# A change to a kernel

A Trainium2 kernel in raw Bass. Each change is traced through the code before it is run; then its result is given, and at the end why.

## The inputs

From the reference program:

~~~python
D_MODEL = 1024
BATCH = 1
SEQ = 512
DEPTH = 1
NSA_HEADS = 16
NSA_KV_GROUPS = 2
NSA_HEADS_PER_GROUP = NSA_HEADS // NSA_KV_GROUPS
NSA_HEAD_DIM = 64
CMP_BLOCK = 32
CMP_STRIDE = 16
CMP_HIDDEN = 256
SLC_BLOCK = 64
SLC_TOPN = 16
WINDOW = 512
Q_BLOCK = 128
ROPE_THETA = 500000.0
ROPE_DIM = NSA_HEAD_DIM // 4
FORCED_SCORE = 1.0e4
RET_HEADS = 8
RET_KEY_DIM = 64
RET_VAL_DIM = 128
RET_CHUNK = 128
RET_ROPE_THETA = 10000.0
D_FF = 2816
EPS = 1e-6
GN_EPS = 1e-5
NEG_INF = -1e30
NSA_Q_W = NSA_HEADS * NSA_HEAD_DIM
NSA_KV_W = NSA_KV_GROUPS * NSA_HEAD_DIM
NSA_GATE_W = 3 * NSA_HEADS
RET_QK_W = RET_HEADS * RET_KEY_DIM
RET_V_W = RET_HEADS * RET_VAL_DIM
IN_WIDTHS = (NSA_Q_W, NSA_KV_W, NSA_KV_W, NSA_KV_W, NSA_KV_W, NSA_KV_W, NSA_KV_W,
             NSA_GATE_W, RET_QK_W, RET_QK_W, RET_V_W, RET_V_W, 2 * D_MODEL)
D_IN = sum(IN_WIDTHS)
CHUNK = 64
D_MIX = D_MODEL
DIFF_HEADS = 4
DIFF_QK_DIM = 64
DIFF_V_DIM = 2 * DIFF_QK_DIM
DIFF_WIDTH = DIFF_HEADS * DIFF_V_DIM
def setup_inputs(seed=0):
    out = dict(first_inputs(seed))
    for name, value in second_inputs(seed + 1).items():
        if name != "x":
            out[name + "_2"] = value
    return out
def setup_inputs(seed=0):
    import zlib
    import numpy as np
    out = dict(_drawn_inputs(seed))
    spreads = {}
    factors = {'ffn1_norm': 5.458,
     'mix_norm': 4.074,
     'cmp_pos_emb': 3.727,
     'ret_gn_gain': 8.0,
     'ffn2_norm': 7.522,
     'final_norm': 2.933,
     'rel_bias_2': 3.162,
     'ada_b_2': 4.879,
     'norm_g_2': 3.673,
     'diff_q_norm_2': 8.0,
     'diff_k_norm_2': 8.0,
     'diff_lambda_2': 5.944,
     'diff_sub_norm_2': 4.576,
     'mla_q_a_norm_2': 8.0,
     'mla_kv_a_norm_2': 8.0,
     'w_uq_2': 3.551,
     'w_uk_2': 3.914,
     'mla_q_norm_2': 8.0,
     'mla_k_norm_2': 8.0}
    for name, (base, spread) in spreads.items():
        noise = np.random.default_rng([zlib.crc32(name.encode()), seed]).standard_normal(out[name].shape)
        drawn = base * np.exp(spread * noise) if base else spread * noise
        out[name] = __import__('jax').numpy.asarray(drawn.astype(out[name].dtype))
    for name, factor in factors.items():
        out[name] = (out[name] * factor).astype(out[name].dtype)
    return out
~~~

## The kernel

This version passes the check below. Parts that the changes do not touch are left out, as marked.

~~~python
from contextlib import ExitStack
import math
import numpy as np
import concourse.bass as bass
from concourse import mybir
F32 = mybir.dt.float32
F32R = mybir.dt.float32r
BF16 = mybir.dt.bfloat16
I32 = mybir.dt.int32
ALU = mybir.AluOpType
# ... lines 11 to 16 stand in the diff
NT = S // P
FF = 2816
KF = FF // P
HALF_F = KF // 2
EPS = 1e-6
GN_EPS = 1e-5
NEG = -1e30
HEADS = 16
GROUPS = 2
DH = 64
NCMP = (S - 32) // 16 + 1
NCP = 32
NROW = 2 * NCP
RH = 8
SCALE = DH ** -0.5
MLA_SCALE = 192 ** -0.5
LAM_INIT = 0.8 - 0.6 * math.exp(-0.3 * 0)
W_Q, W_KC, W_VC, W_KS, W_VS, W_KW, W_VW, W_G = 0, 1024, 1152, 1280, 1408, 1536, 1664, 1792
W_RQ, W_RK, W_RV, W_RG, W_GM = 1840, 2352, 2864, 3888, 4912
Z_DQ, Z_DK, Z_DV, Z_CQ, Z_CKV, Z_KR, Z_G = 0, 512, 1024, 1536, 1792, 1920, 1984
STEP_BUCKET = list(range(15, -1, -1)) + list(range(17, 32))
STEP_AT = [-3.0e8, -90, -63, -45, -31, -22, -15, -11, -7, -6, -5, -4, -3, -2, -1, 0,
           1, 2, 3, 4, 5, 6, 7, 8, 12, 16, 23, 32, 46, 64, 91]
NSTEP = 32
STEPS = 12
STEP_ORDER = [0, 2, 4, 6, 1, 3, 5, 7]
C_ID, C_ONE = 0, 128
C_COSN, C_SINN, C_COSR, C_SINR = (256 + 512 * i for i in range(4))
C_SWAP, C_CAUS, C_CM01, C_CADD = (2304 + 128 * i for i in range(4))
C_PERM = C_CADD + 128
C_MISC = C_PERM + 128
C_HALF = C_MISC + 8
C_Z1, C_Z2, C_ZK = C_HALF, C_HALF + 64, C_HALF + 128
C_END = C_HALF + 256
(G_F1, G_MIX, G_F2, G_FIN, G_N2, G_GN) = (8 * i for i in range(6))
G_DQ, G_DK, G_SUB, G_QA, G_KVA, G_QN, G_QP, G_KN, G_KP, G_LAM = 48, 49, 50, 51, 53, 54, 55, 56, 57, 58
G_C, G_ADAB, G_MOD, G_EPS, G_GNEPS, G_MISC, G_RST = 64, 72, 96, 124, 125, 126, 132
G_END = 136
G_EPS2, G_ROOT, G_OUT = 120, 0, 8
N_VEC = 96
def constants():
    c = np.zeros((P, C_END), np.float32)
    c[:, C_ID:C_ID + P] = np.eye(P)
    c[:, C_ONE:C_ONE + P] = 1.0
    c[:, C_Z1 + 31] = 1.0
    c[:64, C_Z2 + 30] = 1.0
    c[64:, C_Z2 + 31] = 1.0
    c[:64, C_ZK:C_ZK + 2] = 1.0
    for b in (0, 64):
        for i in range(8):
            c[b + i + 8, C_SWAP + b + i] = 1.0
            c[b + i, C_SWAP + b + i + 8] = 1.0
    t = np.arange(S, dtype=np.float32)
    for half, rot, theta, cc, cs in ((8, 16, 500000.0, C_COSN, C_SINN), (32, 64, 10000.0, C_COSR, C_SINR)):
        f = (np.float32(theta) ** (-(np.arange(half, dtype=np.float32) * np.float32(2.0) / np.float32(rot)))).astype(np.float32)
        ang = (t[None, :] * f[:, None]).astype(np.float32).astype(np.float64)
        c[:, cc:cc + S] = 1.0
        for b in (0, 64):
            for o in (0, half):
                c[b + o:b + o + half, cc:cc + S] = np.cos(ang)
                c[b + o:b + o + half, cs:cs + S] = np.sin(ang) if o else -np.sin(ang)
    k = np.arange(P)
    c[:, C_CAUS:C_CAUS + P] = np.where(k[None, :] <= k[:, None], 0.0, NEG)
    for j in range(NT):
        q = j * P + np.arange(P)
        seen = np.zeros((P, NCP), np.float32)
        seen[:, :NCMP] = (16 * np.arange(NCMP)[None, :] + 31) <= q[:, None]
        c[:, C_CM01 + j * NCP:C_CM01 + (j + 1) * NCP] = seen
        c[:, C_CADD + j * NCP:C_CADD + (j + 1) * NCP] = np.where(seen > 0, 0.0, NEG)
    for rep in range(4):
        for i, b in enumerate(STEP_BUCKET):
            c[b, C_PERM + rep * NSTEP + i] += 1.0
            if i:
                c[STEP_BUCKET[i - 1], C_PERM + rep * NSTEP + i] -= 1.0
            c[rep * NSTEP + i, C_MISC] = STEP_AT[i]
    c[:, C_MISC + 1] = (10000.0 ** (-((np.arange(P) % 32).astype(np.float32) / np.float32(32)).astype(np.float64))).astype(np.float32)
    c[k % 64 < 32, C_MISC + 1] *= -1.0
    lg = np.log(1.0 - 2.0 ** (-5.0 - np.arange(RH)))
    d = np.arange(S)[None, :] - np.arange(P)[:, None]
    decay = np.where(d[None] >= 0, np.exp(np.maximum(d, 0)[None] * lg[:, None, None]), 0.0) * SCALE
    return c, decay.astype(np.float32)
def build(nc, A, out):
    ctx = ExitStack()
    with ctx:
        ctx.enter_context(nc.allow_non_contiguous_dma(reason="short vectors of one number a feature"))
        names = {}
        def sem(name):
# ... lines 104 to 110 stand in the diff
                offset = base[0]
                base[0] += (size + 31) // 32 * 32
            assert offset + size <= 229344, (name, offset + size)
            return nc.alloc_sbuf_tensor_at(name, shape, dt, offset=offset)
        cst = at("cst", [P, C_END], F32)
        col = at("col", [P, G_END], F32)
        mstat = at("mstat", [P, 2, 16], F32)
        x = at("x", [P, KD, S], F32)
        h_hi = at("h_hi", [P, KD, S], F32R)
        h_lo = at("h_lo", [P, KD, S], F32R)
        xg = at("xg", [P, KD, S], F32, base[0] - KD * S * 4)
        w_raw = [at(f"w_raw{i}", [P, 2048], F32) for i in range(2)]
        w_hi = [at(f"w_hi{i}", [P, 2048], F32R) for i in range(2)]
        w_lo = [at(f"w_lo{i}", [P, 2048], F32R) for i in range(2)]
        ARENA = base[0]
        KB = 1024
        u_hi = at("u_hi", [P, HALF_F, S], F32R, ARENA)
        u_lo = at("u_lo", [P, HALF_F, S], F32R, ARENA + 22 * KB)
        silu = [at(f"silu{i}", [P, S], F32, ARENA + (44 + 2 * i) * KB) for i in range(2)]
        act_f = at("act_f", [P, S], F32, ARENA + 48 * KB)
        ada_sum = at("ada_sum", [P, 3 * D], F32, ARENA + 50 * KB)
        ada_w = [at(f"ada_w{i}", [P, 3 * D // 2], F32, ARENA + 62 * KB + i * 6 * KB) for i in range(3)]
        sq = [at(f"sq{i}", [P, S], F32, ARENA + (84 + 2 * i) * KB) for i in range(2)]
        std = at("std", [P, S], F32, ARENA + 88 * KB)
        sq_w = [at(f"sq_w{i}", [P, S], F32, ARENA + (50 + 2 * i) * KB) for i in range(2)]
        sqsum_w = at("sqsum_w", [P, S], F32, ARENA + 54 * KB)
        std_w = at("std_w", [P, S], F32, ARENA + 56 * KB)
        rsx = at("rsx", [P, S], F32, ARENA + 96 * KB)
        rs = std
        tmp = at("tmp", [P, S], F32, ARENA + 92 * KB)
        tmp2 = at("tmp2", [P, S], F32, ARENA + 94 * KB)
        sqsum = at("sqsum", [P, S], F32, ARENA + 80 * KB)
        swapped = [at(f"swapped{i}", [P, S], F32, ARENA + kb * KB) for i, kb in enumerate((94, 27, 90, 32))]
        sqg = [at(f"sqg{i}", [P, S], F32, ARENA + (60 + 2 * i) * KB) for i in range(2)]
        sqgsum = at("sqgsum", [P, S], F32, ARENA + 64 * KB)
        rsf = at("rsf", [P, S], F32, ARENA + 78 * KB)
        xin = at("xin", [P, NT, D], F32, ARENA)
        xsq = at("xsq", [P, D], F32, ARENA + 84 * KB)
        xstat = at("xstat", [P, 3, NT], F32, ARENA + 98 * KB + 32)
        vrow = at("vrow", [N_VEC, P], F32, ARENA + 16 * KB)
        a_hi = at("a_hi", [P, KD, S], F32R, ARENA)
        a_lo = at("a_lo", [P, KD, S], F32R, ARENA + 16 * KB)
        N0 = ARENA + 32 * KB
        qT = at("qT", [P, KD, S], F32, N0)
        kv_c = at("kv_c", [P, 2, S], F32, N0 + 16 * KB)
        kv_s = at("kv_s", [P, 2, S], F32, N0 + 20 * KB)
        kz = at("kz", [P, 2, GROUPS, S], F32, N0 + 24 * KB)
        mask = at("mask", [P, S], F32, N0 + 32 * KB)
        vtok = at("vtok", [P, NT, 256], F32, N0 + 40 * KB)
        gates = at("gates", [P, NT, 48], F32, N0 + 44 * KB)
        T3 = at("T3", [P, 2, 16, NROW], F32, ARENA)
        w1 = at("w1", [P, 16, 256], F32, ARENA + 8 * KB + 256)
        w1v = [at(f"w1v{i}", [P, n, 256], F32, o) for i, (n, o) in enumerate(((8, ARENA + 84 * KB), (4, ARENA + 80 * KB), (4, N0 + 34 * KB)))]
        hid = at("hid", [P, 256], F32, ARENA + 25 * KB)
        posT = at("posT", [P, 2, 16], F32, ARENA + 25 * KB)
        pos_tok = at("pos_tok", [16, P], F32, ARENA + 26 * KB + 64)
        gl = [at(f"gl{i}", [P, 256], F32, ARENA + (27 + i) * KB) for i in range(2)]
        hidT = at("hidT", [P, 2, 2, GROUPS, NCP], F32, ARENA + 29 * KB)
        w2 = at("w2", [P, 2, 2, 128], F32, ARENA + 30 * KB)
        hrep = at("hrep", [P, 2, GROUPS, 4, NCP], F32, N0 + 20 * KB)
        kcz = at("kcz", [P, 2, GROUPS, NCP], F32, N0 + 45 * KB)
        kcr = at("kcr", [P, GROUPS, NCP], F32, N0 + 45 * KB + 512)
        vcz = at("vcz", [P, 4, GROUPS, DH], F32, ARENA + 78 * KB)
        pTc = at("pTc", [P, NT, 4, P], F32, N0 + 16 * KB)
        sc = [at(f"sc{i}", [P, HEADS, NCP], F32, N0 + (34 + 2 * i) * KB) for i in range(2)]
        sstat = at("sstat", [P, 3, HEADS], F32, N0 + 38 * KB)
        kct = [at(f"kct{i}", [P, GROUPS, NCP], F32, N0 + 38 * KB + 512 + 256 * i) for i in range(2)]
        Pm = [at(f"Pm{i}", [P, 2, S], F32, ARENA + (80 + 4 * i) * KB) for i in range(2)]
        PTm = [at(f"PTm{i}", [P, 2, S], F32, ARENA + (88 + 4 * i) * KB) for i in range(2)]
        rq = at("rq", [P, 4, S], F32, N0)
        rk = at("rk", [P, 4, S], F32, N0 + 8 * KB)
        rv = at("rv", [P, NT, 1024], F32, N0 + 16 * KB)
        dec = [at(f"dec{i}", [P, S], F32, N0 + (40 + 2 * i) * KB)[:, :] for i in range(2)] + [cst[:, C_COSN:C_COSN + S], cst[:, C_SINN:C_SINN + S]]
        rS = [at(f"rS{i}", [P, S], F32, N0 + (44, 46, 36, 38)[i] * KB) for i in range(4)]
        rsum = at("rsum", [P, NT, 4], F32, ARENA + 98 * KB)
        rstd = at("rstd", [P, S], F32, N0 + 38 * KB)
        rinv = at("rinv", [P, S], F32, N0 + 44 * KB)
        ro = at("ro", [P, RH, S], F32, ARENA + 80 * KB)
        r_hi = at("r_hi", [P, KD, S], F32R, N0)
        r_lo = at("r_lo", [P, KD, S], F32R, N0 + 16 * KB)
        rout = at("rout", [P, S], F32, N0 + 36 * KB)
        rsil = [at(f"rsil{i}", [P, S], F32, N0 + (32, 34, 40, 42)[i] * KB) for i in range(4)]
        m_hi = at("m_hi", [P, KD, S], F32R, ARENA + 64 * KB)
        m_lo = at("m_lo", [P, KD, S], F32R, ARENA + 80 * KB)
        sg = [cst[:, C_COSN:C_COSN + S], cst[:, C_SINN:C_SINN + S]]
        mixed, mt = cst[:, C_COSR:C_COSR + S], cst[:, C_SINR:C_SINR + S]
        ang = [at(f"ang{i}", [P, S], F32, ARENA + (50 + 2 * i) * KB) for i in range(4)]
        posi = at("posi", [P, S], I32, ARENA + 58 * KB)
        poci = at("poci", [P, NT], I32, ARENA + 76 * KB)
        rbt = at("rbt", [32, 4], F32, ARENA + 76 * KB + 64)
        sc_f = at("sc_f", [P, KD], F32, ARENA + 82 * KB)
        lamt = at("lamt", [P, 8], F32, ARENA + 76 * KB + 192)
        step = [at(f"step{i}", [P, S], BF16, ARENA + (16 + i) * KB) for i in range(STEPS)]
        bout = [at(f"bout{i}", [P, S], F32, ARENA + (28 + 2 * i) * KB) for i in range(2)]
        EARLY = 16
        first_step = [at(f"first_step{i}", [P, S], BF16, ARENA + (66 + i if i < 6 else 42 + i) * KB) for i in range(EARLY)]
        step_of = lambda i: first_step[i] if i < EARLY else step[(i - EARLY) % STEPS]
        hn = [tmp, tmp2, sqg[0], sqg[1]]
        thr = at("thr", [P, P], F32, ARENA + 72 * KB)
        dcol = at("dcol", [P, 4], F32, ARENA + 72 * KB + 512)
        dsig = at("dsig", [P, 4], F32, ARENA + 72 * KB + 544)
        wf = at("wf", [P, 48], F32, ARENA + 73 * KB)
        wsig = at("wsig", [P, 48], F32, ARENA + 73 * KB + 512)
        step_w = [at(f"step_w{i}", [P, 48], BF16, ARENA + 74 * KB + 512 + 192 * i) for i in range(6)]
# ... lines 215 to 222 stand in the diff
        lim = col[:, G_MISC:G_MISC + NT]
        neglam = col[:, G_LAM:G_LAM + 1]
        dq = at("dq", [P, 4, S], F32, ARENA)
        dk = at("dk", [P, 4, S], F32, ARENA + 8 * KB)
        dv = at("dv", [P, NT, 512], F32, ARENA + 32 * KB)
        cqt = at("cqt", [P, 2, S], F32, ARENA + 40 * KB)
        ckr = at("ckr", [P, 2, S], F32, ARENA + 44 * KB)
        c_hi = at("c_hi", [P, 3, S], F32R, ARENA + 48 * KB)
        c_lo = at("c_lo", [P, 3, S], F32R, ARENA + 54 * KB)
        qm = at("qm", [P, 6, S], F32, ARENA + 60 * KB)
        kn = at("kn", [P, 4, S], F32, ARENA + 72 * KB)
        vm = at("vm", [P, NT, 512], F32, ARENA + 16 * KB)
        hidden = [pen] + [at(f"hidden{i}", [P, S], F32, ARENA + (52 + 2 * i) * KB)[:, :] for i in range(2)] + [posb]
        bias = at("bias", [P, NT, S], F32, ARENA + 40 * KB)
        latent2 = at("latent2", [P, 2, S], F32, ARENA + 56 * KB)
        latent_out = [cosM, sinM, latent2[:, 0, :], latent2[:, 1, :]]
        diff = at("diff", [P, 4, S], F32, ARENA + 72 * KB)
        diff_out = [diff[:, i, :] for i in range(4)]
        gate_out = [at(f"gate_out{i}", [P, S], F32, ARENA + (60 + 2 * i) * KB) for i in range(2)]
        z_hi = at("z_hi", [P, KD, S], F32R, ARENA + 16 * KB)
        z_lo = at("z_lo", [P, KD, S], F32R, ARENA + 32 * KB)
        osb = at("osb", [P, NT, D], F32, ARENA)
        gate_row = at("gate_row", [P, D], F32, ARENA + 48 * KB)
        mod_rows = [at(f"mod_rows{i}", [P, S], F32, ARENA + (62 + 2 * i) * KB) for i in range(2)]
        gate_b = at("gate_b", [P, S], F32, ARENA + 66 * KB)
        mod_turn = at("mod_turn", [16, P], F32, ARENA + 78 * KB)
        mod_dram = nc.dram_tensor("mod_scratch", [3 * D], F32, kind="Internal").ap()
        bias_dram = nc.dram_tensor("bias_scratch", [4, S, S], F32, kind="Internal").ap()
        bank = [ctx.enter_context(nc.psum_tensor(f"bank{i}", [P, S], F32)) for i in range(4)]
        turned = ctx.enter_context(nc.psum_tensor("turned", [P, 2, S], F32))
        bank += [turned[:, i, :] for i in range(2)]
        bank += [ctx.enter_context(nc.psum_tensor(f"bank{i}", [P, S], F32)) for i in (6, 7)]
        ident = cst[:, C_ID:C_ID + P]
        ones = cst[:, C_ONE:C_ONE + P]
        slabs = []
        first_slab, first_acc = {}, {}
        n_acc = [0]
        def rows(w):
            return w.rearrange("(k p) n -> p k n", p=P)
        def stage(name, items, accs):
            first_slab[name] = len(slabs)
            first_acc[name] = n_acc[0]
            slabs.extend(items)
            n_acc[0] += accs
        def cols_slab(w, *spans, kt=KD):
            parts, c = [], 0
            for c0, c1 in spans:
                parts.append((0, kt, c, c + c1 - c0, w[:, :, c0:c1]))
                c += c1 - c0
            return (parts, kt, c)
        order = []
        def ffn_slabs(f):
            wg, wu = rows(A[f + "_w_gate"][0]), rows(A[f + "_w_up"][0])
            wd = rows(A[f + "_w_down"][0])
            for half in range(2):
                items = []
                for m in range(half * HALF_F, (half + 1) * HALF_F):
                    items.append(([(0, 8, 0, P, wg[:, :, m * P:(m + 1) * P]),
                                   (8, 16, 0, P, wu[:, :, m * P:(m + 1) * P])], 16, P))
                stage(f"{f}_up{half}", items, 2 * HALF_F)
                items = [([(0, HALF_F, 0, P, wd[:, half * HALF_F:(half + 1) * HALF_F, m * P:(m + 1) * P])], HALF_F, P)
                         for m in range(KD)]
                stage(f"{f}_down{half}", items, KD)
        stage("xT", [], 4)
        ffn_slabs("ffn1")
        wi = rows(A["w_in"][0])
        stage("qk", [cols_slab(wi, (c, c + 256)) for c in range(0, W_KS, 256)]
              + [cols_slab(wi, (W_KS, W_VS), (W_KW, W_VW))], 12)
        stage("vg", [cols_slab(wi[:, 4 * i:4 * i + 4, :], (W_VS, W_KW), (W_VW, W_RQ), kt=4) for i in range(2)], 4)
        stage("rqk", [cols_slab(wi, (c, c + 256)) for c in range(W_RQ, W_RV, 256)], 8)
        stage("rv", [cols_slab(wi[:, k:k + 4, :], (c, c + 512), kt=4) for c in (W_RV, W_RV + 512) for k in (0, 4)], 8)
        stage("rg", [cols_slab(wi, (c, c + 256)) for c in range(W_RG, W_GM, 256)], 8)
        wna, wnr = rows(A["w_branch_nsa"][0]), rows(A["w_branch_ret"][0])
        items = []
        for m in range(KD):
            items.append(([(0, 8, 0, P, wi[:, :, W_GM + m * P:W_GM + (m + 1) * P]),
                           (8, 16, 0, P, wna[:, :, m * P:(m + 1) * P])], 16, P))
            items.append(([(0, 8, 0, P, wi[:, :, W_GM + D + m * P:W_GM + D + (m + 1) * P]),
                           (8, 16, 0, P, wnr[:, :, m * P:(m + 1) * P])], 16, P))
        stage("merge", items, 32)
# ... lines 303 to 658 left out
                act.activation(step_of(i)[:, :], posb, ACT.Sign, bias=tsig[:, b:b + 1]).then_inc(sem("sign_ready"), 1)
# ... lines 660 to 827 left out
                act.wait_ge(sem("wide_used"), max(done_wide, 6 if h == 0 else 11 if h == 2 else 0))
# ... lines 829 to 889 left out
        def _(pe):
# ... lines 891 to 957 left out
            def widen(batch, quarter, row, n=1):
# ... lines 959 to 961 left out
                    pe.wait_ge(sem("wide_used"), j)
                elif j >= 3:
                    pe.wait_ge(sem("wide_used"), 3 if j < 5 else 21 if 21 <= j < 23 else j - 1)
                r = slice(32 * quarter, 32 * quarter + 32)
                if n == 1:
                    c = 32 * (quarter % 2) + row
                    tick(pe.matmul(wide_bank(j)[:, :], pick[:, c:c + 1].to_broadcast([P, P]), rs_rows[quarter // 2][:, :], start=True, stop=True), "wide_full")
# ... lines 969 to 1012 left out
            def ffn(f, n):
                for half in range(2):
                    for m in range(HALF_F):
# ... lines 1016 to 1019 left out
                        if f == "ffn2" and half == 0 and m == 3:
# ... lines 1021 to 1024 left out
                            pe.matmul(bank[4][:, 0:4], cst[0:32, C_PERM:C_PERM + P], rbt[:, :], start=True, stop=True)
# ... lines 1026 to 1174 left out
            for u in range(U0):
# ... lines 1176 to 1189 left out
                if u == 7:
                    pe.wait_ge(sem("kcr_ready"), 1)
                    pe.matmul(bank[7][:, 0:64], cst[:, C_SWAP:C_SWAP + P], kcr[:, :, :], start=True, stop=True).then_inc(sem("cmp_swap"), 1)
# ... lines 1193 to 1291 left out
                    pe.wait_ge(sem("sign_ready" if i % 2 else "step_ready"), i // 2 + 1)
# ... lines 1293 to 1332 left out
                    pe.wait_ge(sem("wide_used"), 3)
# ... lines 1334 to 1347 left out
            def widen_diff(j):
# ... lines 1349 to 1351 left out
                pe.wait_ge(sem("wide_used"), n)
                both = pick_wide[:, quarter % 2, 2 * (j % 2):2 * (j % 2) + 2, :].rearrange("p r n -> p (r n)")
                tick(pe.matmul(wide_bank(n)[:, :], both, rs_rows[quarter // 2][:, :], start=True, stop=True), "wide_full")
# ... lines 1355 to 1396 left out
                    pe.wait_ge(sem("wide_used"), 15 + 2 * h)
# ... lines 1398 to 1480 left out
        def _(dve):
# ... lines 1482 to 1521 left out
                dve.wait_ge(sem("dve_seq"), count.get("dve_seq", 0))
# ... lines 1523 to 1544 left out
            def final_norm():
# ... lines 1546 to 1558 left out
                for h in (slice(0, 64), slice(64, P)):
                    done(dve.tensor_copy(pick[h, :], ident[h, h]))
# ... lines 1561 to 1572 left out
            def inverse(batch, parts=slice(0, P)):
# ... lines 1574 to 1578 left out
                done(dve.tensor_copy(rs_rows[0][a, :], rs[a, :]))
                if batch == 2:
                    done(dve.tensor_sub(rs_rows[0][b, :], rs[a, :], rs_rows[0][a, :]), "srs")
                    return
                done(dve.tensor_sub(rs_rows[0][b, :], rs[a, :], rs_rows[0][a, :]))
                done(dve.tensor_copy(rs_rows[1][b, :], rs[b, :]))
                done(dve.tensor_sub(rs_rows[1][a, :], rs[b, :], rs_rows[1][b, :]), "srs")
            def scaled(dst, src, g, name="dve_seq"):
                j = count.get("wide_used", 0)
                dve.wait_ge(sem("wide_full"), j + 1)
                done(dve.scalar_tensor_tensor(dst, src, col[:, g:g + 1], wide_bank(j)[:, :], ALU.mult, ALU.mult), "wide_used")
# ... lines 1590 to 1803 left out
                    done(dve.tensor_scalar(hidT[:, :, i, :, 0:NCMP], turned, 0.5, None, ALU.mult), "dve_seq" if i else "hidT_ready")
# ... lines 1805 to 2025 left out
                    dve.wait_ge(sem("wide_full"), j + 1)
# ... lines 2027 to 2079 left out
                    dve.wait_ge(sem("sign_ready"), 64)
# ... lines 2081 to 2143 left out
            for v in range(len(UNITS2)):
# ... lines 2145 to 2154 left out
                if v == 7:
                    for i in range(2):
                        done(dve.tensor_copy(pick_wide[:, i, :, :], pick[:, 32 * i:32 * i + 4].unsqueeze(2).to_broadcast([P, 4, 64])), "pick_spread")
# ... lines 2158 to 2206 left out
~~~

## The check

Each version is built for the chip and then run in the instruction-level simulator with its race detector on. The run must end, and the outputs must be finite and agree with the reference within bounds. A version can fail by a data race, a semaphore race, a deadlock, NaN or inf, wrong values, a read of memory that it has not written, or a refusal by the build. The simulator fills memory that was never written with NaN and refuses most reads of bytes that still belong to an earlier tile.

## Change 1, to the kernel above

~~~diff
--- before.py
+++ after.py
@@ -11,6 +11,7 @@
 ACT = mybir.ActivationFunctionType
 AX = mybir.AxisListType.X
 P = 128
+BASE = 16704
 S = 512
 D = 1024
 KD = D // P
@@ -104,7 +105,7 @@
             if name not in names:
                 names[name] = ctx.enter_context(nc.semaphore(name))
             return names[name]
-        base = [16512]
+        base = [BASE]
         def at(name, shape, dt, offset=None):
             size = int(np.prod(shape[1:])) * 4
             if offset is None:
@@ -215,8 +216,8 @@
         step_r = at("step_r", [P, 48], F32, ARENA + 74 * KB + 512 + 192 * 6)
         tsig = at("tsig", [P, P], F32, ARENA + 74 * KB)
         nsq = [at(f"nsq{i}", [P, S], F32, ARENA + (80 + 2 * i) * KB) for i in range(4)]
-        rs_rows = [at("rs_rows0", [P, S], F32R, 16512 + 4 * C_SWAP), at("rs_rows1", [P, S], F32R, ARENA + 90 * KB)]
-        pick = at("pick", [P, 64], F32R, 16512 + 4 * C_PERM)
+        rs_rows = [at("rs_rows0", [P, S], F32R, BASE + 4 * C_SWAP), at("rs_rows1", [P, S], F32R, ARENA + 90 * KB)]
+        pick = at("pick", [P, 64], F32R, BASE + 4 * C_PERM)
         pick_wide = at("pick_wide", [P, 2, 4, 64], F32R, ARENA + 68 * KB)
         cosM, sinM = cst[:, C_COSN:C_COSN + S], cst[:, C_SINN:C_SINN + S]
         posb, pen = cst[:, C_COSR:C_COSR + S], cst[:, C_SINR:C_SINR + S]
~~~

### Trace

1. The hunks in order.
 - Hunk 1 adds the module constant `BASE = 16704` after `P = 128`.
 - Hunk 2 replaces `base = [16512]` by `base = [BASE]`, the running byte offset for every `at(...)` call without an offset: `cst`, `col`, `mstat`, `x`, `h_hi`, `h_lo`, `w_raw`, `w_hi`, `w_lo`, and through them `ARENA` and `N0`.
 - Hunk 3 replaces the literal 16512 by `BASE` in `rs_rows[0]` (`BASE + 4 * C_SWAP`) and `pick` (`BASE + 4 * C_PERM`). No PSUM bank, semaphore, shape or loop index changes.

2. Name resolution. `BASE` is bound at module level before `build` is defined, and `build` reads it only when called. The printed lines assign no other `BASE`; the closure list is `base`, a different name. The name resolves to 16704.

3. Do the aliases still lie on `cst`? `cst = at("cst", [P, C_END], F32)` is the first call without an offset, so it takes 16704. Column `C_SWAP` = 2304 lies at 16704 + 9216 = 25920, exactly where `rs_rows[0]` starts. It runs 2048 bytes, columns 2304 to 2815, ending at `C_PERM` = 2816. `pick` starts at 16704 + 11264 = 27968, which is column 2816, and covers 64 columns to 2879. Both fit inside `C_END` = 3208. Had only hunk 2 been made, the aliases would have sat 48 columns early; hunk 3 moves them with `cst`, so the overlay is the same columns as before.

4. Does the overlay still respect the readers of `cst`? The readers `cst[:, C_SWAP:C_SWAP + P]` and `cst[0:32, C_PERM:C_PERM + P]` meet the same columns of the aliases as before, because the relative distance is unchanged. The writers, such as `dve.tensor_copy(pick[h, :], ident[h, h])`, and the waits around them are untouched, so any order between them is the same order over the same relative bytes.

5. Space, in bytes. `cst` is 3208 * 4 = 12832, `col` 544, `mstat` 128, all multiples of 32: 13504 together. `x`, `h_hi`, `h_lo` take 3 * 16384 = 49152. The six weight buffers take 6 * 8192 = 49152. The sum is 111808. `ARENA` goes from 128320 to 16704 + 111808 = 128512.

6. Does the arena's top pass the assert at 229344? The limit leaves 229344 - 128512 = 100832 bytes. The highest printed tensor is `xstat` at 98 * 1024 + 32 = 100384, size 3 * 4 * 4 = 48, end 100432. `rsum` ends at 100352 + 64 = 100416, `rsx` at 100352, `m_lo`, `ro` and `PTm[1]` at 98304. The top absolute address is 128512 + 100432 = 228944, which is 400 bytes under the assert. It is also under the 224 KiB (229376) that the Trainium skill's SBUF page gives as active.

7. The low end. That page reserves 16 KiB (16384) for DMA descriptors; the old start stood 128 bytes above, the new one 320 above. Moving upward leaves bytes 16512 to 16703 unused by these tensors, and no printed access addresses them.

8. Other offsets derived from the base. `xg` uses `base[0] - KD * S * 4` straight after `h_lo`, so it still lies on `h_lo`. `ARENA = base[0]` and all arena tensors shift by 192 as one block; every pairwise overlap in the arena is preserved, and no arena tensor gains an overlap with the weight buffers. `rs_rows[1]` and `pick_wide` are arena-relative and move along.

9. Is alignment lost? 16704 / 32 = 522, so each auto-allocated offset stays a multiple of 32. The SBUF page asks only for a start at a multiple of the element size; 192 divides by 4 and by 2, so F32, F32R, I32 and BF16 views are legal. 16704 is not a multiple of 128, but the earlier `x` at 30016 was not one either; now it is 30208 = 236 * 128. For DMA transposes the page asks 32-byte alignment, and a shift of 192 = 6 * 32 keeps any such address.

10. Could a literal 16512 survive elsewhere? Every printed allocation uses `BASE`, `base` or `ARENA`; code in the left-out ranges cannot be judged here.

11. Weighing. The riskiest access is `rs_rows[0]` written over `cst`, closed by `BASE + 4 * C_SWAP` matching the `base = [BASE]` start. The space sum closes with 400 bytes spare. Nothing in ordering or values changes, so a pass is expected.

Verdict before the run: it passes the check (chance of passing: 96 in 100).

### Result

The version passed the check. It also gave the right result on a Trainium2 chip.

## Why change 1 passed

A near version failed with a data race:

~~~text
RaceCondition: Single-core race (core 0)
WRITE(cst_49) without proper synchronization with prior op READ(rs_rows0_207) which is PE instruction #6982, but this WRITE is only synchronized with PE instructions through #6909.
Prior Instruction I-10963 :  PE Matmult wait:S[wide_used]>=3 out=[dt.float32@bank6_set:[[512, 128], [1, 512]]] in=[dt.float32r@rs_rows0_207_set:[[512, 128], [1, 512]], dt.float32r@pick_209_set+4:[[64, 128], [0, 128]]] start_tensor_calc=True stop_tensor_calc=True tile_size=(128, 128) tile_position=(0, 0)  update:S[wide_full]++1
[cut]
~~~

From that version to this one:

~~~diff
--- before.py
+++ after.py
@@ -12,4 +12,5 @@
 AX = mybir.AxisListType.X
 P = 128
+BASE = 16704
 S = 512
 D = 1024
@@ -105,5 +106,5 @@
                 names[name] = ctx.enter_context(nc.semaphore(name))
             return names[name]
-        base = [16512 + 192]
+        base = [BASE]
         def at(name, shape, dt, offset=None):
             size = int(np.prod(shape[1:])) * 4
@@ -216,6 +217,6 @@
         tsig = at("tsig", [P, P], F32, ARENA + 74 * KB)
         nsq = [at(f"nsq{i}", [P, S], F32, ARENA + (80 + 2 * i) * KB) for i in range(4)]
-        rs_rows = [at("rs_rows0", [P, S], F32R, 16512 + 4 * C_SWAP), at("rs_rows1", [P, S], F32R, ARENA + 90 * KB)]
-        pick = at("pick", [P, 64], F32R, 16512 + 4 * C_PERM)
+        rs_rows = [at("rs_rows0", [P, S], F32R, BASE + 4 * C_SWAP), at("rs_rows1", [P, S], F32R, ARENA + 90 * KB)]
+        pick = at("pick", [P, 64], F32R, BASE + 4 * C_PERM)
         pick_wide = at("pick_wide", [P, 2, 4, 64], F32R, ARENA + 68 * KB)
         cosM, sinM = cst[:, C_COSN:C_COSN + S], cst[:, C_SINN:C_SINN + S]
~~~

The place most easily broken is the overlay of `rs_rows[0]` and `pick` on `cst`. These are separate tensors at hand-computed addresses, so their position inside `cst` is right only if they use its start.

In the near version `cst` began at 16512 + 192 = 16704, while the aliases kept 16512. `rs_rows[0]` then began at 25728, column 2256 of `cst`, and ran to column 2767. `C_SINR` fills columns 1792 to 2303, so its last 48 columns lay under `rs_rows[0]`. The kernel reuses that block as `pen`, `mt` and `hidden[0]`. The message shows a matmul (PE #6982) reading `rs_rows0_207` and a later `WRITE(cst_49)` synchronized with PE only through #6909. It names no column and no writing instruction, so a write through one of those `C_SINR` views is the likely pair.

Here `BASE + 4 * C_SWAP` is 25920, column 2304, one past `C_SINR`; the alias ends at 2815, and `pick` starts at 2816. The layout again matches the first kernel, moved up by 192 bytes. The deciding rule, that an alias must move with the tensor it lies on, comes from the code's address arithmetic; the message shows the price of breaking it.

The trace in hindsight. The forecast was right. Step 3 decided it: it placed both aliases column by column on `cst` and saw that with hunk 2 alone they "would have sat 48 columns early", which is the near version's fault. It did not add that those 48 columns belong to `C_SINR`. Recounted: `ARENA` is 128512, the highest printed tensor ends at 228944, and 400 bytes remain under the assert. One attribution in the trace is wrong: step 9 credits the 32-byte alignment of DMA transposes to the SBUF page, but that rule stands on the DMA page; its conclusion holds. Step 10 leaned on left-out lines for a surviving literal; the pass on the simulator and the correct result on the chip settle that doubt for this kernel.

To carry over. When the base address of a tensor moves, recompute every alias placed on it by a literal address, and list which of its columns each alias covers before and after: a shift of 48 columns is enough to put an alias under a neighbouring block whose reuse nothing orders against it.
